# A change to a kernel

A Trainium2 kernel in Tile. Each change is traced through the code before it is run; then its result is given, and at the end why.

## The inputs

From the reference program:

~~~python
D_MODEL = 1024
BATCH = 1
SEQ = 256
DEPTH = 2
N_A_LAYERS = DEPTH // 2
N_B_LAYERS = DEPTH - N_A_LAYERS
N_SUBLAYERS = 3
GLA_HEADS = 4
GLA_DK = D_MODEL // 2 // GLA_HEADS
GLA_DV = D_MODEL // GLA_HEADS
GLA_GATE_RANK = 16
GLA_TAU = 16.0
GLA_CHUNK = 64
MLA_HEADS = 8
QK_NOPE = 128
QK_ROPE = 64
V_HEAD = 128
KV_LORA = 256
Q_LORA = 384
ROPE_THETA = 10000.0
Q_BLOCK = 128
D_FF = 2816
EPS = 1e-6
MAX_POS_OFFSET = 1024
kernel_name = 'gla_mla_yoco_hybrid'
_drawn_inputs = setup_inputs
def setup_inputs(seed: int = 0) -> dict:
    key = jax.random.key(seed)
    ks = jax.random.split(key, 24)
    D = D_MODEL
    f32 = jnp.float32
    def w(k, shape, fan_in):
        return jax.random.normal(k, shape, f32) * fan_in ** -0.5
    def gain(k, shape):
        return 1.0 + 0.1 * jax.random.normal(k, shape, f32)
    def bias(k, shape):
        return 0.01 * jax.random.normal(k, shape, f32)
    gla_in_cols = 2 * GLA_HEADS * GLA_DK + 2 * GLA_HEADS * GLA_DV + GLA_GATE_RANK
    offsets = jax.random.randint(ks[2], (BATCH, 1), 0, MAX_POS_OFFSET, dtype=jnp.int32)
    return {
        'x': jax.random.normal(ks[0], (BATCH, SEQ, D), f32),
        'c': jax.random.normal(ks[1], (BATCH, D), f32),
        'positions': offsets + jnp.arange(SEQ, dtype=jnp.int32)[None, :],
        'cond_w': w(ks[3], (DEPTH, D, 3 * N_SUBLAYERS * D), D),
        'cond_b': bias(ks[4], (DEPTH, 3 * N_SUBLAYERS * D)),
        'norm_g': gain(ks[5], (DEPTH, N_SUBLAYERS, 2, D)),
        'ffn_w_gu': w(ks[6], (DEPTH, 2, D, 2 * D_FF), D),
        'ffn_w_down': w(ks[7], (DEPTH, 2, D_FF, D), D_FF),
        'gla_w_in': w(ks[8], (N_A_LAYERS, D, gla_in_cols), D),
        'gla_w_gate_up': w(ks[9], (N_A_LAYERS, GLA_GATE_RANK, GLA_HEADS * GLA_DK), GLA_GATE_RANK),
        'gla_b_gate': 0.1 * jax.random.normal(ks[10], (N_A_LAYERS, GLA_HEADS * GLA_DK), f32),
        'gla_g_out': gain(ks[11], (N_A_LAYERS, GLA_DV)),
        'gla_w_out': w(ks[12], (N_A_LAYERS, GLA_HEADS * GLA_DV, D), GLA_HEADS * GLA_DV),
        'kv_g_in': gain(ks[13], (D,)),
        'kv_cond_w': w(ks[14], (D, 2 * D), D),
        'kv_cond_b': bias(ks[15], (2 * D,)),
        'mla_w_kv_a': w(ks[16], (D, KV_LORA + QK_ROPE), D),
        'mla_g_kv': gain(ks[17], (KV_LORA,)),
        'mla_w_kv_b': w(ks[18], (KV_LORA, MLA_HEADS * (QK_NOPE + V_HEAD)), KV_LORA),
        'mla_w_dq': w(ks[19], (N_B_LAYERS, D, Q_LORA), D),
        'mla_g_q': gain(ks[20], (N_B_LAYERS, Q_LORA)),
        'mla_w_uq': w(ks[21], (N_B_LAYERS, Q_LORA, MLA_HEADS * (QK_NOPE + QK_ROPE)), Q_LORA),
        'mla_w_out': w(ks[22], (N_B_LAYERS, MLA_HEADS * V_HEAD, D), MLA_HEADS * V_HEAD),
    }
def setup_inputs(seed=0):
    import zlib
    import numpy as np
    out = dict(_drawn_inputs(seed))
    spreads = {}
    factors = {'kv_cond_b': 8.0, 'mla_g_q': 4.422}
    for name, (base, spread) in spreads.items():
        noise = np.random.default_rng([zlib.crc32(name.encode()), seed]).standard_normal(out[name].shape)
        drawn = base * np.exp(spread * noise) if base else spread * noise
        out[name] = __import__('jax').numpy.asarray(drawn.astype(out[name].dtype))
    for name, factor in factors.items():
        out[name] = (out[name] * factor).astype(out[name].dtype)
    return out
~~~

## The kernel

This version passes the check below. Parts that the changes do not touch are left out, as marked.

~~~python
from contextlib import ExitStack
import heapq
import numpy as np
import concourse.bass as bass
import concourse.tile as tile
from concourse import mybir
from concourse._compat import with_exitstack
F32 = mybir.dt.float32
F32R = mybir.dt.float32r
BF16 = mybir.dt.bfloat16
U8 = mybir.dt.uint8
I32 = mybir.dt.int32
AF = mybir.ActivationFunctionType
ALU = mybir.AluOpType
AX = mybir.AxisListType
P = 128
D = 1024
KT = D // P
NFF = 11
EPS = 1e-6
NEG = -3.0e38
TAU = 16.0
FFN, GLA, MLA = 0, 1, 2
SUBS = [(0, 0, FFN), (0, 1, GLA), (0, 2, FFN), (1, 0, FFN), (1, 1, MLA), (1, 2, FFN)]
LAGS = [10.2799, 7.2443, 9.4799, 6.9606, 4.9599, -4.7389]
CAPS = [32, 28, 26, 31, 30, 31]
CHAIN = -2.2125
SPLIT = [-2.0349, 10.708, -3.7217, -4.1519, 3.4987, -4.2215]
LOAD = 4.1553
SPANS = [74.4236, 65.0, 142.1562, 97.1863, 50.9282, 86.2791]
COND = 18.33
KV_SHIFT = 12.14
AT_ONCE = -1000.0
OPENING = -940.0
PATIENCE = 0.405
NW, NRAW, NCRAW = 34, 4, 4
class Op:
    __slots__ = ("idx", "eng", "fn", "cost", "preds", "succ", "left", "ready", "key", "tiles", "first",
                 "start", "end", "cap", "urgent", "prev", "table", "banks")
class Order:
    LATENCY = {
        "dma": {"scalar": 2.0, "vector": 5.0, "tensor": 1.0},
        "tensor": {"tensor": 0.0, "scalar": 0.2, "vector": 0.2},
        "scalar": {"tensor": 0.27, "scalar": 0.15, "vector": 0.145},
        "vector": {"tensor": 0.256, "scalar": 0.17, "vector": 0.13, "gpsimd": 0.2},
        "gpsimd": {"vector": 0.06},
        "loads": {"vector": 3.0},
    }
    TABLE = {AF.Exp: 1, AF.Ln: 2, AF.Silu: 3, AF.Sin: 4}
    WRITES = ("out", "accum_out", "ap", "dst")
    def __init__(self, tc):
        self.tc, self.nc = tc, tc.nc
        self.ops = []
        self.h = 0
        self.pos = [0.0, 0.0]
        self.off = None
        self.at = None
        self.shift = 0.0
        self.sub = 0
        self.task = None
        self.cap = None
        self.along = self.queue = None
        self.last = {}
        self.hist = {}
        self.tags = {}
        self.tile_tag = {}
        self.tile_ops = {}
    def tile(self, pool, shape, dt, name, tag, bufs):
        t = pool.tile(list(shape), dt, name=name, tag=tag, bufs=bufs)
        self.tags[tag] = bufs
        self.tile_tag[t.tensor.name] = tag
        return t
    class Engine:
        def __init__(self, order, name):
            self.order, self.name = order, name
        def __getattr__(self, method):
            return lambda *args, **kw: self.order.note(self.name, method, args, kw)
    def engine(self, name):
        return Order.Engine(self, name)
    @staticmethod
    def region(ap):
        dims = list(ap.ap)
        step = dims[0][0]
        lo = ap.offset % step if step else ap.offset
        hi = lo + sum(s * (n - 1) for s, n in dims[1:] if s > 0) + 1
        p0 = ap.offset // step if step else 0
        if str(ap.space).endswith(bass.MemoryType.PSUM):
            lo, hi = lo // 512 * 512, -(-hi // 512) * 512
        return p0, p0 + dims[0][1], lo, hi
    def cost(self, eng, method, outs, ins, kw):
        o = outs[0]
        n = 1
        for d in o.shape[1:]:
            n *= d
        psum = any(str(i.space).endswith(bass.MemoryType.PSUM) for i in ins)
        if method == "dma_start":
            src = kw["in_"]
            return max(0.1, n * o.shape[0] * 4 / 360e3)
        if eng == "tensor":
            if method == "transpose":
                return 0.109
            if ins[0].dtype == F32R:
                return n / 2400.0 + 0.003 if n >= 256 else 0.213
            return max(n, 64) * 4 / 2400.0 + 0.005
        if eng == "scalar":
            ptr = sum(1 for k in ("scale", "bias") if isinstance(kw.get(k), bass.AP))
            return 0.833e-3 * n + (0.05 if psum else 0.092) + 0.093 * ptr + (0.09 if "accum_out" in kw else 0.0)
        if eng == "gpsimd":
            return (0.464 + 0.165 * (n - 1)) if kw.get("op") == ALU.pow else 0.05 + 1e-3 * n
        ptr = 0.06 if any(isinstance(kw.get(k), bass.AP) for k in ("scalar", "scalar1", "scalar2")) \
            and (method == "tensor_scalar" or not psum) and method != "tensor_tensor_reduce" else 0.0
        if method in ("tensor_copy", "tensor_scalar", "memset") and not psum \
                and not str(o.space).endswith(bass.MemoryType.PSUM) and n > 1:
            return 0.521e-3 * n + 0.068 + ptr
        if method == "tensor_reduce":
            n = 1
            for d in ins[0].shape[1:]:
                n *= d
        if psum and method in ("tensor_reduce", "tensor_tensor", "copy_predicated"):
            return 1.042e-3 * n + 0.068
        return 1.042e-3 * n + ptr + (0.125 if psum else 0.068) + (0.07 if method == "tensor_tensor_reduce" else 0.0)
    def note(self, eng, method, args, kw):
        nc = self.nc
        names = {"matmul": ("out", "lhsT", "rhs"), "memset": ("ap", "constant")}.get(method, ("out", "in_"))
        kw = dict(zip(names, args), **kw)
        outs = [v for k, v in kw.items() if k in self.WRITES and isinstance(v, bass.AP)]
        ins = [v for k, v in kw.items() if k not in self.WRITES and isinstance(v, bass.AP)]
        op = Op()
        op.idx = len(self.ops)
        op.eng = {"sync": "dma", "gpsimd": "loads"}[eng] if method == "dma_start" else eng
        op.fn = lambda: getattr(getattr(nc, eng), method)(**kw)
        op.table = self.TABLE.get(kw.get("func")) if eng == "scalar" else None
        op.cost = self.cost(eng, method, outs, ins, kw)
        h = self.h
        if self.at is not None:
            op.key = self.at
        else:
            op.key = self.pos[h] + LAGS[self.sub] * h + self.shift
            if eng == "tensor":
                self.pos[h] += op.cost
        if self.off is not None:
            op.key += self.off
        elif op.eng in ("dma", "loads"):
            op.key += LOAD
        elif eng != "tensor":
            op.key += CHAIN
        op.urgent = self.off is None or self.off == AT_ONCE
        op.cap = self.cap
        op.preds, op.tiles, op.first, op.prev, op.banks = {}, [], [], None, set()
        seen = set()
        for aps, write in ((ins, False), (outs, True)):
            for ap in aps:
                if str(ap.space).endswith(bass.MemoryType.DRAM):
                    continue
                name = ap.tensor.name
                r = self.region(ap)
                if eng != "tensor" and str(ap.space).endswith(bass.MemoryType.PSUM):
                    op.banks.update((name, b) for b in range(r[2], r[3], 512))
                hist = self.hist.setdefault(name, [])
                keep = []
                for e in hist:
                    (q, qr, qw) = e
                    if qr[0] < r[1] and r[0] < qr[1] and qr[2] < r[3] and r[2] < qr[3] and q is not op:
                        if write or qw:
                            op.preds[q.idx] = q
                        if write and r[0] <= qr[0] and qr[1] <= r[1] and r[2] <= qr[2] and qr[3] <= r[3]:
                            continue
                    keep.append(e)
                keep.append((op, r, write))
                self.hist[name] = keep
                if name in self.tile_tag and name not in seen:
                    seen.add(name)
                    if name not in self.tile_ops:
                        self.tile_ops[name] = 0
                        op.first.append(name)
                    self.tile_ops[name] += 1
                    op.tiles.append(name)
        if self.along is not None:
            self.tile_ops[self.along] = 0
            op.first.append(self.along)
        if method == "memset" and outs[0].tensor.name in self.tile_tag and self.ops:
            q = self.ops[-1]
            op.preds[q.idx] = q
        if self.queue is not None:
            q = self.last.get(self.queue)
            if q is not None:
                op.preds.setdefault(q.idx, q)
                op.prev = q
            self.last[self.queue] = op
        op.succ = []
        for q in op.preds.values():
            q.succ.append(op)
        op.left = len(op.preds)
        op.ready = 0.0
        self.ops.append(op)
    @staticmethod
    def latency(a, b):
        if b.eng in ("dma", "loads"):
            return 1.25
        if a.eng == "dma" and a.key < OPENING:
            return 1.0
        return Order.LATENCY[a.eng].get(b.eng, 0.2)
    def issue(self):
        engines = ("tensor", "scalar", "vector", "gpsimd", "dma", "loads")
        free = dict.fromkeys(engines, 0.0)
        pending = {e: [] for e in engines}
        avail = {e: [] for e in engines}
        slots = {t: [0.0] * n for t, n in self.tags.items()}
        wait = {t: [] for t in self.tags}
        left = dict(self.tile_ops)
        last = dict.fromkeys(left, 0.0)
        for op in self.ops:
            if op.left == 0:
                heapq.heappush(pending[op.eng], (0.0, op.key, op.idx, op))
        order = []
        table = None
        bank = {}
        while True:
            best = None
            for e in engines:
# ... lines 221 to 224 left out
                else:
                    continue
                if best is None or t < best[0]:
                    best = (t, e)
            if best is None:
                break
            t, e = best
            while pending[e] and pending[e][0][0] <= t + 1e-9:
                _, k, i, op = heapq.heappop(pending[e])
                heapq.heappush(avail[e], (k, i, op))
            if not avail[e]:
                continue
            free[e] = t
# ... lines 238 to 240 left out
            for n in op.first:
                tag = self.tile_tag[n]
                need[tag] = need.get(tag, 0) + 1
            for tag, c in need.items():
                s = slots[tag]
                c += max(0, self.tags[tag] - op.cap) if op.cap is not None and tag == "w" else 0
                if len(s) < c:
                    blocked = (tag, None)
# ... lines 249 to 252 left out
            if blocked:
                if blocked[1] is None:
                    wait[blocked[0]].append(op)
                else:
                    heapq.heappush(pending[e], (blocked[1], k, i, op))
                continue
            after = 0.0
            for b in op.banks:
                q = bank.get(b)
                if q is not None and q.eng != e:
                    after = max(after, q.end + self.latency(q, op))
            if after > t + 1e-9:
                heapq.heappush(pending[e], (after, k, i, op))
                continue
            if op.cost > 0.5 and not op.urgent:
                soon = [p for p in pending[e] if p[3].urgent and p[0] <= t + PATIENCE]
                if soon:
                    heapq.heappush(avail[e], (k, i, op))
# ... lines 271 to 273 left out
            for n in op.first:
                slots[self.tile_tag[n]].pop(0)
            if op.table is not None and op.table != table:
                table, t = op.table, t + 1.28
            op.start, op.end = t, t + op.cost
            free[e] = op.end
            for b in op.banks:
                bank[b] = op
            order.append(op)
            for n in op.tiles:
                left[n] -= 1
                tag = self.tile_tag[n]
                first = 1.25 if tag in ("raw", "craw") else 0.27
                last[n] = max(last[n], op.end + (2.0 if e == "dma" else first))
                if left[n] == 0:
                    tag = self.tile_tag[n]
                    slots[tag].append(last[n])
                    slots[tag].sort()
                    for w in wait[tag]:
                        heapq.heappush(pending[w.eng], (max(w.ready, last[n]), w.key, w.idx, w))
                    wait[tag] = []
            for q in op.succ:
                q.left -= 1
                q.ready = max(q.ready, op.end + (0.0 if q.prev is op else self.latency(op, q)))
                if q.left == 0:
                    heapq.heappush(pending[q.eng], (q.ready, q.key, q.idx, q))
        if len(order) != len(self.ops):
            stuck = {t: len(w) for t, w in wait.items() if w}
            raise RuntimeError(f"no order: {len(order)} of {len(self.ops)} issued, waiting {stuck} at {t:.1f}")
        order.sort(key=lambda o: (o.start, o.idx))
        place = {o.idx: i for i, o in enumerate(order)}
        assert all(place[i] < place[o.idx] for o in order for i in o.preds)
        self.end = max(o.end for o in order)
        prev = {}
        for op in order:
            ins = op.fn().ins
            for tag in {self.tile_tag[n] for n in op.first}:
                if tag in prev and prev[tag].engine != ins.engine:
                    self.tc.add_manual_dep(
# ... lines 313 to 316 left out
class Pair:
    def __init__(self, banks):
        self.banks = banks
    def __getitem__(self, at):
        rows, cols = at
        n = cols.start // 512
        return self.banks[n][rows, cols.start - 512 * n:cols.stop - 512 * n]
def _cody_waite():
    two_pi = 2.0 * np.pi
    parts, rest = [], two_pi
    for _ in range(3):
        m, e = np.frexp(rest)
        part = np.ldexp(np.floor(m * 256.0) / 256.0, e)
        parts.append(float(np.float32(part)))
        rest -= part
    parts.append(float(np.float32(rest)))
    return parts
@with_exitstack
def trunk_kernel(ctx: ExitStack, tc: tile.TileContext, a: dict, out: bass.AP):
    order = Order(tc)
    class nc:
        vector, scalar, tensor = order.engine("vector"), order.engine("scalar"), order.engine("tensor")
        gpsimd, sync = order.engine("gpsimd"), order.engine("sync")
    PSUM = bass.MemoryType.PSUM
    const = ctx.enter_context(tc.tile_pool(name="const", bufs=1))
    pool = ctx.enter_context(tc.tile_pool(name="pool", bufs=1))
    small = ctx.enter_context(tc.tile_pool(name="small", bufs=8))
    psum = ctx.enter_context(tc.tile_pool(name="psum", bufs=2, space=PSUM))
    def wtile(name, dt=F32, shape=(P, 1024)):
        return order.tile(pool, shape, dt, name, "w", NW)
    def raw_tile(tag="raw", bufs=NRAW):
        return order.tile(pool, [P, 1024], F32, tag, tag, bufs)
    def yt():
        return Pair([order.tile(psum, [P, 512], F32, "y", f"y{order.h}", 2) for _ in range(2)])
    def ut():
        return order.tile(psum, [P, 512], F32, "u", f"u{order.h}", 1)
    def tt():
        return order.tile(psum, [P, 512], F32, "t", f"t{order.h}", 1)
    def st(n=8, name="st"):
        return order.tile(small, [P, n], F32, name, f"s{n}", 12)
    warm = const.tile([P, 8], F32, name="warm")
    nc.vector.memset(warm, 0.0)
    nc.scalar.activation(out=warm, in_=warm, func=AF.Silu)
    order.at = -2000.0
    x_sb = [const.tile([P, D], F32, name=f"x{h}") for h in range(2)]
    cact = const.tile([P, D], F32, name="cact")
    crow = const.tile([8, P], F32, name="crow")
    nc.sync.dma_start(out=crow, in_=a["c"].rearrange("o (k p) -> (o k) p", k=8))
    nc.sync.dma_start(out=x_sb[0], in_=a["x"][0])
    NCOL = a["cols"].shape[1]
    cols = const.tile([P, NCOL], F32, name="cols")
    for o, n in ((0, 24), (144, 16)):
        nc.gpsimd.dma_start(out=cols[:, o:o + n], in_=a["cols"][:, o:o + n])
    order.at = -900.0
    for o, n in ((24, 120), (160, NCOL - 160)):
        nc.sync.dma_start(out=cols[:, o:o + n], in_=a["cols"][:, o:o + n])
    order.at = None
    for o in [72 * l + 24 * b + 8 for l in range(2) for b in range(3)] + [248]:
        nc.vector.tensor_scalar(out=cols[:, o:o + 8], in0=cols[:, o:o + 8], scalar1=1.0, scalar2=None, op0=ALU.add)
    C_CB, C_NG, C_KB, C_KG, C_GO, C_GQ, C_GKV = 0, 144, 240, 256, 264, 266, 269
    ident = const.tile([P, P], F32, name="ident")
    nc.gpsimd.memset(ident, 1.0)
    nc.gpsimd.affine_select(out=ident, in_=ident, pattern=[[-1, P]], compare_op=ALU.is_equal,
                            fill=0.0, base=0, channel_multiplier=1)
    junks = [const.tile([P, D], BF16, name=f"junk{i}") for i in range(2)]
    mhalf = const.tile([P, 8], F32, name="mhalf")
    nc.gpsimd.memset(mhalf, -0.5)
    epsilon = const.tile([P, 1], F32, name="epsilon")
    nc.vector.memset(epsilon, EPS)
    def busy(t, n):
        for i in range(n):
            nc.tensor.matmul(t[:, i % 4 * P:(i % 4 + 1) * P], ident, ident, start=True, stop=True)
    t = tt()
    busy(t, 6)
    nc.tensor.transpose(out=t[:, 0:8], in_=crow, identity=ident[0:8, 0:8])
    ccol = const.tile([P, 8], F32, name="ccol")
    nc.scalar.activation(out=ccol, in_=t[:, 0:8], func=AF.Silu)
    for b in range(2):
        t = tt() if b == 0 else ut()
        for i in range(4):
            c = 4 * b + i
            nc.tensor.transpose(out=t[:, i * P:(i + 1) * P], in_=ccol[:, c:c + 1].broadcast_to([P, P]), identity=ident)
        nc.scalar.copy(out=cact[:, b * 512:(b + 1) * 512], in_=t)
    busy(yt().banks[0], 5)
    L = {}
    def late_constants():
        tril = L["tril"] = const.tile([P, P], F32, name="tril")
        after = L["after"] = const.tile([P, P], F32, name="after")
        ind = L["ind"] = const.tile([P, 2], F32, name="ind")
        nc.gpsimd.memset(tril, 1.0)
        nc.gpsimd.affine_select(out=tril, in_=tril, pattern=[[1, P]], compare_op=ALU.is_ge,
                                fill=0.0, base=0, channel_multiplier=-1)
        nc.gpsimd.memset(tril[0:64, 64:128], 0.0)
        nc.gpsimd.memset(after, 1.0)
        nc.gpsimd.affine_select(out=after, in_=after, pattern=[[-1, P]], compare_op=ALU.is_gt,
                                fill=0.0, base=0, channel_multiplier=1)
        nc.gpsimd.memset(after[64:128, 0:64], 0.0)
        nc.gpsimd.memset(ind, 0.0)
        nc.gpsimd.memset(ind[0:64, 0:1], 1.0)
        nc.gpsimd.memset(ind[64:128, 1:2], 1.0)
        for name, m in (("tril_r", tril), ("after_r", after)):
            L[name] = const.tile([P, P], F32R, name=name)
            nc.vector.tensor_copy(out=L[name], in_=m)
        keep = L["keep"] = const.tile([P, 4, P], U8, name="keep")
        for h in range(4):
            nc.vector.tensor_copy(out=keep[:, h, :], in_=tril)
        causal = L["causal"] = const.tile([P, P], F32, name="causal")
        nc.gpsimd.memset(causal, 0.0)
        nc.gpsimd.affine_select(out=causal, in_=causal, pattern=[[-1, P]], compare_op=ALU.is_ge,
                                fill=NEG, base=0, channel_multiplier=1)
        wgate = L["wgate"] = const.tile([P, 512], F32, name="wgate")
        nc.gpsimd.memset(wgate, 0.0)
        nc.sync.dma_start(out=wgate[0:17, :], in_=a["gate_w"])
    cos_sb, sin_sb = [], []
    def rope_tables():
        invf = const.tile([P, 32], F32, name="invf")
        nc.sync.dma_start(out=invf, in_=a["inv_freq"].to_broadcast([P, 32]))
        c1, c2, c3, c4 = _cody_waite()
        magic = 12582912.0
        big = 4096.0
        for h in range(2):
            pi = st(1, "posi").bitcast(I32)
            nc.sync.dma_start(out=pi, in_=a["pos"][h])
            pf = st(1, "posf")
            nc.vector.tensor_copy(out=pf, in_=pi)
            r = const.tile([P, 32], F32, name=f"rot{h}")
            nc.vector.tensor_scalar(out=r, in0=invf, scalar1=pf, scalar2=None, op0=ALU.mult)
            k = const.tile([P, 32], F32, name=f"rotk{h}")
            for mul in (big, 1.0):
                nc.vector.tensor_scalar(out=k, in0=r, scalar1=float(1.0 / (2.0 * np.pi * mul)),
                                        scalar2=magic, op0=ALU.mult, op1=ALU.add)
                nc.vector.tensor_scalar(out=k, in0=k, scalar1=magic, scalar2=None, op0=ALU.subtract)
                for cc in (c1, c2, c3, c4):
                    nc.vector.scalar_tensor_tensor(out=r, in0=k, scalar=-cc * mul, in1=r,
                                                   op0=ALU.mult, op1=ALU.add)
            pi_f = float(np.nextafter(np.float32(np.pi), np.float32(0)))
            nc.vector.tensor_scalar(out=r, in0=r, scalar1=pi_f, scalar2=-pi_f, op0=ALU.min, op1=ALU.max)
            sn = const.tile([P, 32], F32, name=f"sin{h}")
            cs = const.tile([P, 32], F32, name=f"cos{h}")
            nc.scalar.activation(out=sn, in_=r, func=AF.Sin)
            nc.scalar.activation(out=k, in_=r, func=AF.Abs)
            nc.vector.tensor_scalar(out=k, in0=k, scalar1=-1.0, scalar2=float(np.pi / 2),
                                    op0=ALU.mult, op1=ALU.add)
            nc.scalar.activation(out=cs, in_=k, func=AF.Sin)
            cos_sb.append(cs)
            sin_sb.append(sn)
    cache = {}
    def split(src, width, name):
        hi = wtile(f"{name}h", F32R, (P, width))
        lo = wtile(f"{name}l", F32R, (P, width))
        order.off, order.cap = SPLIT[order.sub], CAPS[order.sub]
        order.along, order.queue = lo.tensor.name, "split"
        nc.scalar.copy(out=hi, in_=src)
        order.along = order.queue = None
        nc.vector.tensor_tensor(out=lo, in0=src, in1=hi, op=ALU.subtract)
        order.off = order.cap = None
        return hi, lo
    def weights(key, src, widths):
        if key not in cache:
            got = []
            for t, w in enumerate(widths):
                raw = raw_tile()
                order.queue = "load"
                nc.sync.dma_start(out=raw[:, :w], in_=src[t])
                order.queue = None
                got.append(split(raw[:, :w], w, "w"))
            cache[key] = got
        return cache.pop(key) if order.h else cache[key]
    def mm3(dst, xh, xl, wh, wl, first, last):
        nc.tensor.matmul(dst, xh, wh, start=first, stop=False)
        nc.tensor.matmul(dst, xh, wl, start=False, stop=False)
        nc.tensor.matmul(dst, xl, wh, start=False, stop=last)
    mods = {}
    ready = {}
    def cond_pair(key, src, dests, first=None):
        if key not in mods:
            mods[key] = const.tile([P, 16 if key == "kv" else 24], F32, name=f"mods_{key}")
        for t, (dc, bc) in enumerate(dests):
            v = raw_tile("craw", NCRAW)
            was = order.at
            if first is not None:
                order.at = first + t
            nc.sync.dma_start(out=v, in_=src[t])
            order.at = was
            nc.vector.tensor_tensor_reduce(out=v, in0=v, in1=cact, scale=1.0, scalar=cols[:, bc:bc + 1],
                                           op0=ALU.mult, op1=ALU.add, accum_out=mods[key][:, dc:dc + 1])
    def times_gain(key, j, n, g):
        m = mods[key][:, 8 + j:8 + j + n]
        nc.vector.tensor_tensor(out=m, in0=m, in1=cols[:, g + j:g + j + n], op=ALU.mult)
    def cond_ss(s):
        layer, sub, _ = SUBS[s]
        o = C_CB + layer * 72 + sub * 24
        g = C_NG + (layer * 3 + sub) * 16
        for j in range(8):
            yield lambda j=j: cond_pair(s, a["cond"][layer, sub * 12 + j], [(j, o + j), (8 + j, o + 8 + j)])
        def fin():
            times_gain(s, 0, 8, g)
            ready[("ss", s)] = (mods[s][:, 8:16], mods[s][:, 0:8])
        yield fin
    def cond_kv():
        for j in range(8):
            yield lambda j=j: cond_pair("kv", a["kv_cond"][j], [(j, C_KB + j), (8 + j, C_KB + 8 + j)])
        def fin():
            times_gain("kv", 0, 8, C_KG)
            ready["kv"] = (mods["kv"][:, 8:16], mods["kv"][:, 0:8])
        yield fin
# ... lines 523 to 545 left out
    def conditioning(tasks, span):
        start = order.pos[0]
        for i, task in enumerate(tasks):
            order.at, order.off = start + span * i / len(tasks), COND
            order.task = (start, i / len(tasks))
            task()
        order.task = None
        order.at = order.off = None
    def rstd(dst, ss, n=1):
        v = st(n, "var")
        nc.vector.tensor_scalar(out=v, in0=ss, scalar1=EPS, scalar2=None, op0=ALU.add)
        nc.gpsimd.tensor_tensor(out=dst, in0=v, in1=mhalf[:, :n], op=ALU.pow)
    def x_rstd(x):
        s2 = st(2, "ss2")
        for n in range(2):
            c = slice(n * 512, (n + 1) * 512)
            nc.scalar.activation(out=junks[order.h][:, c], in_=x[:, c], func=AF.Square, scale=1.0 / 32.0,
                                 accum_out=s2[:, n:n + 1])
        v = st(1, "var")
        nc.vector.tensor_scalar(out=v, in0=s2[:, 0:1], scalar1=s2[:, 1:2], scalar2=EPS, op0=ALU.add, op1=ALU.add)
        r = st(1, "rs")
        nc.gpsimd.tensor_tensor(out=r, in0=v, in1=mhalf[:, :1], op=ALU.pow)
        return r
    def post(h, y, gp, dst=None):
# ... lines 570 to 575 left out
        for n in range(2):
            c = slice(n * 512, (n + 1) * 512)
            nc.vector.scalar_tensor_tensor(out=x[:, c], in0=z[:, c], scalar=r, in1=x[:, c],
                                           op0=ALU.mult, op1=ALU.add)
            if dst is not None:
                nc.sync.dma_start(out=dst[:, c], in_=x[:, c])
    HL = 2
    XS = 2
    HI = [0, 1]
    def to_hilo(src32, hi, lo, act=False):
        if act:
            nc.scalar.copy(out=hi, in_=src32)
        else:
            nc.vector.tensor_copy(out=hi, in_=src32)
        nc.vector.tensor_tensor(out=lo, in0=src32, in1=hi, op=ALU.subtract)
    def pre(h, mod, keep=False):
# ... lines 592 to 601 left out
        for b in range(2):
            t = tt() if b == 0 else ut()
            for i in range(4):
                c = 4 * b + i
                nc.tensor.transpose(out=t[:, i * P:(i + 1) * P], in_=xs[:, c * P:(c + 1) * P], identity=ident)
            for i in range(4):
                c = 4 * b + i
                if b == 0:
                    nc.scalar.activation(out=h32[:, c, :], in_=t[:, i * P:(i + 1) * P], func=AF.Identity,
                                         scale=sc[:, c:c + 1], bias=sh[:, c:c + 1])
                else:
# ... lines 613 to 622 left out
    def transposed(src, n, hi, lo, gain=None):
        for b in range((n + 3) // 4):
            cs = range(4 * b, min(4 * b + 4, n))
            t = tt()
            for i, c in enumerate(cs):
                nc.tensor.transpose(out=t[:, i * P:(i + 1) * P], in_=src[:, c * P:(c + 1) * P], identity=ident)
            if gain is None:
                w = len(cs) * P
                nc.scalar.copy(out=hi[:, 4 * b:4 * b + len(cs), :], in_=t[:, :w])
                nc.vector.tensor_tensor(out=lo[:, 4 * b:4 * b + len(cs), :], in0=t[:, :w],
                                        in1=hi[:, 4 * b:4 * b + len(cs), :], op=ALU.subtract)
            else:
                for i, c in enumerate(cs):
                    nc.scalar.activation(out=hi[:, c, :], in_=t[:, i * P:(i + 1) * P], func=AF.Copy,
                                         scale=gain(c))
                    nc.vector.scalar_tensor_tensor(out=lo[:, c, :], in0=t[:, i * P:(i + 1) * P],
                                                   scalar=gain(c), in1=hi[:, c, :],
                                                   op0=ALU.mult, op1=ALU.subtract)
    def project_out(key, name, src_hi, src_lo, y):
        for j in range(4):
            ws = weights((key, j), a[name][j], [1024, 1024])
            for t in range(2):
                k = 2 * j + t
                for n in range(2):
                    c = slice(n * 512, (n + 1) * 512)
                    mm3(y[:, c], src_hi[:, k, :], src_lo[:, k, :], ws[t][0][:, c], ws[t][1][:, c],
                        k == 0, k == KT - 1)
    NS = 4
    first = {}
    class Sides:
        def __init__(self, tiles, h):
            self.tiles, self.h = tiles, h
        def __getitem__(self, at):
            k = at[1]
            return self.tiles[k // 4][:, k % 4, self.h, :]
    def start():
        o = C_CB
        both = (P, 4, 2, P)
        xT = [wtile("xT", F32, both) for _ in range(2)]
        def normed(h):
            order.h = h
            xs = wtile("xs")
            v, r = st(1, "var"), st(1, "rs")
            order.at = (-600.0, -580.0)[h]
            nc.vector.tensor_tensor_reduce(out=xs, in0=x_sb[h], in1=x_sb[h], scale=1.0 / D, scalar=epsilon,
                                           op0=ALU.mult, op1=ALU.add, accum_out=v)
            nc.gpsimd.tensor_tensor(out=r, in0=v, in1=mhalf[:, :1], op=ALU.pow)
            for b in range(2):
                c = slice(b * 512, (b + 1) * 512)
                if h == 0:
                    nc.scalar.activation(out=xs[:, c], in_=x_sb[h][:, c], func=AF.Copy, scale=r)
                else:
                    nc.vector.tensor_scalar(out=xs[:, c], in0=x_sb[h][:, c], scalar1=r, scalar2=None, op0=ALU.mult)
            order.at = None
            for b in range(2):
                t = tt() if b == 0 else ut()
                for i in range(4):
                    c = 4 * b + i
                    nc.tensor.transpose(out=t[:, i * P:(i + 1) * P], in_=xs[:, c * P:(c + 1) * P], identity=ident)
                order.at = (-595.0, -575.0)[h]
                nc.scalar.copy(out=xT[b][:, :, h, :], in_=t.rearrange("p (i k) -> p i k", i=4))
                order.at = None
            order.h = 0
        hi = [wtile("hhi", F32R, both) for _ in range(2)]
        lo = [wtile("hlo", F32R, both) for _ in range(2)]
        h32 = [wtile("h32", F32, both) for _ in range(2)]
        hh = [(Sides(hi, h), Sides(lo, h)) for h in range(2)]
        us = []
        m = None
        for k in range(KT):
            if k == 0:
                normed(0)
                order.at = -590.0
            cond_pair(0, a["cond"][0, k], [(k, o + k), (8 + k, o + 8 + k)], -1000.0 + 10 * k)
            times_gain(0, k, 1, C_NG)
            order.at = None
            w = []
            for p in range(2):
                raw = raw_tile()
                order.queue = "load"
                order.at = -1000.0 + 10 * k + 4 + p
                nc.sync.dma_start(out=raw, in_=a["w_start"][k, p])
                order.queue = None
                order.at = (-574.0, -560.0)[p] if k == 0 else None
                w.append(split(raw, 1024, "w"))
                order.at = None
            if k == 0:
                order.at = -995.5
                nc.sync.dma_start(out=x_sb[1], in_=a["x"][1])
                order.at = None
                normed(1)
                for h in range(2):
                    order.h = h
                    y = yt()
                    us.append([ut(), tt(), y.banks[0], y.banks[1]])
                order.h = 0
                order.pos[1] = order.pos[0]
                m = mods[0]
            b, e = k // 4, k % 4
            for h in range(2):
# ... lines 723 to 725 left out
                for dst in (hi, h32):
                    nc.scalar.activation(out=dst[b][:, e, h], in_=xT[b][:, e, h], func=AF.Identity,
                                         scale=m[:, 8 + k:9 + k], bias=m[:, k:k + 1])
                nc.vector.tensor_tensor(out=lo[b][:, e, h], in0=h32[b][:, e, h], in1=hi[b][:, e, h],
# ... lines 730 to 744 left out
    def gated(u, sg=None):
        if sg is None:
            sg = order.tile(pool, [P, 256], F32, "sg", "sg", 3)
        nc.scalar.activation(out=sg, in_=u[:, 0:256], func=AF.Silu)
        nc.vector.tensor_tensor(out=sg, in0=u[:, 256:512], in1=sg, op=ALU.mult)
        return sg
    def ffn(h, s, hh):
        layer, sub, _ = SUBS[s]
        f = 0 if sub == 0 else 1
        hi, lo = hh
        y = yt()
        def down(j, sg):
            ghi = order.tile(pool, [P, 2, P], F32R, "ghi", "ghi", 2)
            glo = order.tile(pool, [P, 2, P], F32R, "glo", "glo", 2)
            transposed(sg, 2, ghi, glo)
            ws = weights(("dn", s, j), a["w_dn"][(layer * 2 + f) * NFF + j], [1024, 1024])
            for n in range(2):
                for t in range(2):
                    c = slice(n * 512, (n + 1) * 512)
                    mm3(y[:, c], ghi[:, t, :], glo[:, t, :], ws[t][0][:, c], ws[t][1][:, c],
                        j == 0 and t == 0, j == NFF - 1 and t == 1)
        due = []
        for j in range(NFF):
            if (h, j) in first:
                due.append((j, first.pop((h, j))))
            else:
                u = ut()
                for q in range(2):
                    ws = weights(("gu", s, j, q), a["w_gu"][((layer * 2 + f) * NFF + j) * 2 + q], [1024, 1024])
                    for t in range(2):
                        wh = ws[t][0].rearrange("p (k n) -> p k n", k=2)
                        wl = ws[t][1].rearrange("p (k n) -> p k n", k=2)
                        for e in range(2):
                            k = q * 4 + t * 2 + e
                            mm3(u, hi[:, k, :], lo[:, k, :], wh[:, e, :], wl[:, e, :], k == 0, k == KT - 1)
                due.append((j, gated(u)))
            while len(due) > 1 or due and j == NFF - 1:
                down(*due.pop(0))
        return y
    states = {}
    def gla(h, s, hh):
        hi, lo = hh
        def column(idx, widths_k, n):
            u = ut()
            k = 0
            for pi, piece in enumerate(a["gla_in"][idx]):
                ws = weights(("gin", idx, pi), piece, [kk * n for kk in widths_k[pi]])
                for (wh, wl), kk in zip(ws, widths_k[pi]):
                    wh = wh.rearrange("p (k n) -> p k n", k=kk)
                    wl = wl.rearrange("p (k n) -> p k n", k=kk)
                    for e in range(kk):
                        mm3(u[:, :n], hi[:, k, :], lo[:, k, :], wh[:, e, :], wl[:, e, :], k == 0, k == KT - 1)
                        k += 1
            return u
# ... lines 799 to 801 left out
        gl = order.tile(small, [P, P], F32, "gl", "gl", 2)
# ... lines 803 to 810 left out
        glT = order.tile(small, [P, P], F32, "glT", "glT", 2)
        nc.vector.tensor_copy(out=glT, in_=t[:, 0:P])
        z = tt()
        nc.tensor.matmul(z, glT, L["wgate"], start=True, stop=True)
# ... lines 815 to 829 left out
        def summed(dst, mask):
            nc.tensor.matmul(dst, mask, lah, start=True, stop=False)
            nc.tensor.matmul(dst, mask, lal, start=False, stop=True)
# ... lines 833 to 843 left out
            nc.tensor.matmul(dec_ps[:, 2 * hd:2 * hd + 2], la[:, hd * P:(hd + 1) * P], L["ind"], start=True, stop=True)
# ... lines 845 to 929 left out
    def rope(dst, src, cs, sn, nh):
        cb = cs.rearrange("p (o d) -> p o d", o=1).broadcast_to([P, nh, 32])
        sb = sn.rearrange("p (o d) -> p o d", o=1).broadcast_to([P, nh, 32])
        t = wtile("rt", F32, (P, 2, nh, 32))
        x1, x2 = src[:, :, 0:32], src[:, :, 32:64]
        nc.vector.tensor_tensor(out=dst[:, :, 0:32], in0=x1, in1=cb, op=ALU.mult)
        nc.vector.tensor_tensor(out=t[:, 0], in0=x2, in1=sb, op=ALU.mult)
        nc.vector.tensor_tensor(out=dst[:, :, 32:64], in0=x1, in1=sb, op=ALU.mult)
        nc.vector.tensor_tensor(out=t[:, 1], in0=x2, in1=cb, op=ALU.mult)
        nc.vector.tensor_tensor(out=dst[:, :, 0:32], in0=dst[:, :, 0:32], in1=t[:, 0], op=ALU.subtract)
        nc.vector.tensor_tensor(out=dst[:, :, 32:64], in0=dst[:, :, 32:64], in1=t[:, 1], op=ALU.add)
    def mla_kv(h, xn):
# ... lines 942 to 953 left out
        kvs["krT", h] = const.tile([P, 2, P], F32, name=f"krT{h}")
# ... lines 955 to 1001 left out
    def mla(h, s, hh):
# ... lines 1003 to 1019 left out
        r = st(1, "rsq")
        nc.gpsimd.tensor_tensor(out=r, in0=v1, in1=mhalf[:, :1], op=ALU.pow)
        nc.vector.tensor_scalar(out=cq, in0=cq, scalar1=r, scalar2=None, op0=ALU.mult)
        qhi = wtile("qhi", F32R, (P, 3, P))
        qlo = wtile("qlo", F32R, (P, 3, P))
        transposed(cq, 3, qhi, qlo, gain=lambda c: cols[:, C_GQ + c:C_GQ + c + 1])
        qn_ps = yt()
        for k in range(3):
            ws = weights(("uqn", k), [a["uq_n"][k]], [1024])
# ... lines 1029 to 1047 left out
        for b in range(2):
            t = tt()
            for i in range(4):
                nc.tensor.transpose(out=t[:, i * P:(i + 1) * P], in_=qn[:, (4 * b + i) * P:(4 * b + i + 1) * P],
                                    identity=ident)
            nc.scalar.copy(out=qT[:, 4 * b:4 * b + 4, :], in_=t)
        t = tt()
        for i in range(4):
            nc.tensor.transpose(out=t[:, i * P:(i + 1) * P], in_=qr[:, 1, i * P:(i + 1) * P], identity=ident)
        nc.scalar.copy(out=qrT, in_=t)
        ohi, olo = wtile("ahi", F32R, (P, 8, P)), wtile("alo", F32R, (P, 8, P))
        nb = h + 1
        for g in range(2):
            pr = wtile("pr", F32, (P, 4, nk))
            for gg in range(nb):
# ... lines 1063 to 1079 left out
                for i in range(per):
                    nc.scalar.activation(out=pr[:, gg * per + i, :], in_=sv[:, i, :], func=AF.Exp, scale=scale,
                                         bias=mx[:, i:i + 1], accum_out=sm[:, i:i + 1])
                nc.vector.reciprocal(out=sm[:, :per], in_=sm[:, :per])
# ... lines 1084 to 1087 left out
            for kb in range(nb):
                t = tt()
                for i in range(4):
                    nc.tensor.transpose(out=t[:, i * P:(i + 1) * P], in_=pr[:, i, kb * P:(kb + 1) * P], identity=ident)
                nc.scalar.copy(out=pT[:, kb], in_=t)
            o = tt()
            for i in range(4):
                hd = 4 * g + i
                for kb in range(nb):
                    nc.tensor.matmul(o[:, i * P:(i + 1) * P], kvs["v", kb][:, hd * P:(hd + 1) * P], pT[:, kb, i, :],
                                     start=(kb == 0), stop=(kb == nb - 1))
            nc.scalar.copy(out=ohi[:, 4 * g:4 * g + 4, :], in_=o)
            nc.vector.tensor_tensor(out=olo[:, 4 * g:4 * g + 4, :], in0=o, in1=ohi[:, 4 * g:4 * g + 4, :],
                                    op=ALU.subtract)
        y = yt()
        project_out("mout", "mla_out", ohi, olo, y)
        return y
    def half(h):
        order.h = h
        for s, (layer, sub, kind) in enumerate(SUBS):
            order.sub = s
            if h == 0:
                tasks = list(cond_gate(s))
                if s + 1 < len(SUBS):
                    tasks += cond_ss(s + 1)
                if s == 3:
                    tasks += cond_kv()
                conditioning(tasks, SPANS[s])
                if s == 0:
                    late_constants()
                if s == 2:
                    rope_tables()
            if s == 0:
                hh = begin[h]
            else:
                hh, xn = pre(h, ready[("ss", s)], s == 3)
                if s == 3:
                    kv_x = xn
            if kind == MLA:
                order.shift = KV_SHIFT
                mla_kv(h, kv_x)
                order.shift = 0.0
            y = {FFN: ffn, GLA: gla, MLA: mla}[kind](h, s, hh)
            post(h, y, ready[("gp", s)], out[h] if s == len(SUBS) - 1 else None)
    begin = start()
    half(0)
    half(1)
    order.issue()
def _pieces(w, kts, col0, n):
    k = w.shape[0] // P
    v = w[:, col0:col0 + n].reshape(k, P, n).transpose(1, 0, 2)
    res, o = [], 0
    for kk in kts:
        res.append(np.ascontiguousarray(v[:, o:o + kk]).reshape(P, kk * n))
        o += kk
    return res
def _halves(v):
    return np.ascontiguousarray(np.swapaxes(v.reshape(*v.shape[:-1], 2, 1024), -2, -3))
def _layout(i):
    L = {}
# ... lines 1148 to 1159 left out
    def col(v):
        return np.asarray(v).reshape(-1, P).T
    L["cols"] = np.ascontiguousarray(np.concatenate(
        [col(i["cond_b"]), col(i["norm_g"]), col(i["kv_cond_b"]), col(i["kv_g_in"]), col(i["gla_g_out"]),
         col(i["mla_g_q"]), col(i["mla_g_kv"])], axis=1))
# ... lines 1165 to 1191 left out
def kernel(**inputs):
    import concourse.bacc as bacc
    from concourse.bass_utils import run_bass_kernel_spmd
    L = _layout({k: np.asarray(v) for k, v in inputs.items()})
    nc = bacc.Bacc("TRN2", target_bir_lowering=False, num_devices=1)
    arrays, a = {}, {}
    for name, v in L.items():
        arrays[f"in_{name}"] = v
        a[name] = nc.dram_tensor(f"in_{name}", v.shape, mybir.dt.from_np(v.dtype), kind="ExternalInput").ap()
    out = nc.dram_tensor("out", (2, P, D), F32, kind="ExternalOutput").ap()
# ... lines 1202 to 1211 left out
~~~

## The check

Each version is built for the chip and then run in the instruction-level simulator with its race detector on. The run must end, and the outputs must be finite and agree with the reference within bounds. A version can fail by a data race, a semaphore race, a deadlock, NaN or inf, wrong values, a read of memory that it has not written, or a refusal by the build. The simulator fills memory that was never written with NaN and refuses most reads of bytes that still belong to an earlier tile. Tile gives a tile its slot at its first write; tiles of one tag take their slots in the order in which the code first writes them, while other ready work may be reordered; a deadlock over slots is found when the kernel is built. The race detector takes semaphore waits and drains, with what follows from them, as order. Queue order serves between TensorE's matmuls and transposes, except in the row-tile case below; on another engine it does not order a compute instruction's write after an earlier compute instruction's read, whatever the distance. It also counts as data races, when nothing orders them, two engines on one PSUM bank and 32-partition quadrant, reads included; two matmuls from different row tiles of one tiling mode into one bank and quadrant; and two Pool instructions in which different Q7 cores both read or both write the same 16 partitions, the cores being counted from each operand's start partition. A wait on an engine's compute instruction covers its earlier compute instructions. Most reads of SBUF or PSUM bytes last written under another tensor's name are refused, padding included.

## Change 1, to the kernel above

~~~diff
--- before.py
+++ after.py
@@ -31,6 +31,7 @@
 COND = 18.33
 KV_SHIFT = 12.14
 AT_ONCE = -1000.0
+BUSY = [2, 1, 5, 9]
 OPENING = -940.0
 PATIENCE = 0.405
 NW, NRAW, NCRAW = 34, 4, 4
@@ -59,7 +60,7 @@
         self.sub = 0
         self.task = None
         self.cap = None
-        self.along = self.queue = None
+        self.along = self.queue = self.after = self.after_eng = None
         self.last = {}
         self.hist = {}
         self.tags = {}
@@ -181,6 +182,8 @@
         if method == "memset" and outs[0].tensor.name in self.tile_tag and self.ops:
             q = self.ops[-1]
             op.preds[q.idx] = q
+        if self.after is not None and eng == self.after_eng:
+            op.preds.setdefault(self.after.idx, self.after)
         if self.queue is not None:
             q = self.last.get(self.queue)
             if q is not None:
@@ -357,7 +360,12 @@
     warm = const.tile([P, 8], F32, name="warm")
     nc.vector.memset(warm, 0.0)
     nc.scalar.activation(out=warm, in_=warm, func=AF.Silu)
+    ident = const.tile([P, P], F32, name="ident")
     order.at = -2000.0
+    nc.gpsimd.memset(ident, 1.0)
+    nc.gpsimd.affine_select(out=ident, in_=ident, pattern=[[-1, P]], compare_op=ALU.is_equal,
+                            fill=0.0, base=0, channel_multiplier=1)
+    made = order.ops[-1]
     x_sb = [const.tile([P, D], F32, name=f"x{h}") for h in range(2)]
     cact = const.tile([P, D], F32, name="cact")
     crow = const.tile([8, P], F32, name="crow")
@@ -365,8 +373,10 @@
     nc.sync.dma_start(out=x_sb[0], in_=a["x"][0])
     NCOL = a["cols"].shape[1]
     cols = const.tile([P, NCOL], F32, name="cols")
+    order.after, order.after_eng = made, "gpsimd"
     for o, n in ((0, 24), (144, 16)):
         nc.gpsimd.dma_start(out=cols[:, o:o + n], in_=a["cols"][:, o:o + n])
+    order.after = None
     order.at = -900.0
     for o, n in ((24, 120), (160, NCOL - 160)):
         nc.sync.dma_start(out=cols[:, o:o + n], in_=a["cols"][:, o:o + n])
@@ -374,10 +384,6 @@
     for o in [72 * l + 24 * b + 8 for l in range(2) for b in range(3)] + [248]:
         nc.vector.tensor_scalar(out=cols[:, o:o + 8], in0=cols[:, o:o + 8], scalar1=1.0, scalar2=None, op0=ALU.add)
     C_CB, C_NG, C_KB, C_KG, C_GO, C_GQ, C_GKV = 0, 144, 240, 256, 264, 266, 269
-    ident = const.tile([P, P], F32, name="ident")
-    nc.gpsimd.memset(ident, 1.0)
-    nc.gpsimd.affine_select(out=ident, in_=ident, pattern=[[-1, P]], compare_op=ALU.is_equal,
-                            fill=0.0, base=0, channel_multiplier=1)
     junks = [const.tile([P, D], BF16, name=f"junk{i}") for i in range(2)]
     mhalf = const.tile([P, 8], F32, name="mhalf")
     nc.gpsimd.memset(mhalf, -0.5)
@@ -387,17 +393,18 @@
         for i in range(n):
             nc.tensor.matmul(t[:, i % 4 * P:(i % 4 + 1) * P], ident, ident, start=True, stop=True)
     t = tt()
-    busy(t, 6)
+    busy(t, BUSY[0])
     nc.tensor.transpose(out=t[:, 0:8], in_=crow, identity=ident[0:8, 0:8])
     ccol = const.tile([P, 8], F32, name="ccol")
     nc.scalar.activation(out=ccol, in_=t[:, 0:8], func=AF.Silu)
+    busy(yt().banks[0], BUSY[1])
     for b in range(2):
         t = tt() if b == 0 else ut()
         for i in range(4):
             c = 4 * b + i
             nc.tensor.transpose(out=t[:, i * P:(i + 1) * P], in_=ccol[:, c:c + 1].broadcast_to([P, P]), identity=ident)
         nc.scalar.copy(out=cact[:, b * 512:(b + 1) * 512], in_=t)
-    busy(yt().banks[0], 5)
+    busy(yt().banks[0], BUSY[2])
     L = {}
     def late_constants():
         tril = L["tril"] = const.tile([P, P], F32, name="tril")
@@ -655,6 +662,7 @@
         def __getitem__(self, at):
             k = at[1]
             return self.tiles[k // 4][:, k % 4, self.h, :]
+    powers = []
     def start():
         o = C_CB
         both = (P, 4, 2, P)
@@ -667,6 +675,7 @@
             nc.vector.tensor_tensor_reduce(out=xs, in0=x_sb[h], in1=x_sb[h], scale=1.0 / D, scalar=epsilon,
                                            op0=ALU.mult, op1=ALU.add, accum_out=v)
             nc.gpsimd.tensor_tensor(out=r, in0=v, in1=mhalf[:, :1], op=ALU.pow)
+            powers.append(order.ops[-1])
             for b in range(2):
                 c = slice(b * 512, (b + 1) * 512)
                 if h == 0:
@@ -692,6 +701,7 @@
         for k in range(KT):
             if k == 0:
                 normed(0)
+                busy(yt().banks[0], BUSY[3])
                 order.at = -590.0
             cond_pair(0, a["cond"][0, k], [(k, o + k), (8 + k, o + 8 + k)], -1000.0 + 10 * k)
             times_gain(0, k, 1, C_NG)
@@ -1114,7 +1124,9 @@
                     tasks += cond_kv()
                 conditioning(tasks, SPANS[s])
                 if s == 0:
-                    late_constants()
+                    order.after, order.after_eng = powers[1], "vector"
+                late_constants()
+                order.after = None
                 if s == 2:
                     rope_tables()
             if s == 0:
~~~

### Trace

1. Hunks in order.
- `BUSY = [2, 1, 5, 9]`: counts for warm-up matmuls.
- `Order.__init__`: new fields `after`, `after_eng`, both None.
- `note`: adds `self.after` as a predecessor for ops whose `eng == after_eng`; touches only the kernel's own ordering.
- `ident` creation (GpSimd memset, affine_select) moves ahead under `order.at = -2000.0`; `made` is the affine_select.
- The two GpSimd DMAs into `cols` get `made` as predecessor.
- Old `ident` block removed.
- `busy` count 6 becomes 2 on a `t0` tile; a new `yt()` with 1 matmul; the last one stays 5. PSUM tag `y0`, 2 slots.
- `powers` list, filled in `normed`.
- New `busy(yt().banks[0], 9)` after `normed(0)`, tag `y0`.
- `late_constants()` leaves `if s == 0:`; only the setting of `after` stays inside.

2. `ident`. Is it written before its first read? memset, then affine_select, then the `busy` matmuls in program order; `note` records read-after-write through `hist`. The removed block carried no waits of its own. `made` has `op.eng == "gpsimd"`, and for a successor of kind "loads" `latency` returns 1.25 at its first line, so no table lookup fails. No cycle: `ident` does not depend on `cols`. The new GpSimd neighbours are the memset/affine_select pair on the same tile, same start partition, followed by DMA issues on other tensors; `mhalf` memset is independent.

3. The `after` edge. The test uses `eng`, the caller's name "gpsimd", so the `cols` DMAs match. It is set before `op.left = len(op.preds)`, so counts are consistent. `order.after = None` closes the window.

4. Busy tiles. `busy(t, 2)` writes columns 0:256 of the `t0` tile with start=True; the transpose then overwrites columns 0:8, and the Silu reads only `t[:, 0:8]`, which the transpose wrote. With n = 9, `i % 4` gives column blocks 0,1,2,3,0,1,2,3,0, all within 512 columns of one bank, fp32 SBUF operands, all full 128-row tiles, so TensorE queue order suffices.

5. Slots of `y0`. Each `yt()` makes two tiles but only `banks[0]` is written; the unwritten one never enters `tile_ops` and takes no slot, as Tile gives a slot at first write. Three busy tiles now use `y0` (1, 5, 9 matmuls), each released after its own last matmul, with no reader. They depend only on `ident`. The later `y = yt()` for h = 0 needs both slots and holds them until `gated` reads. Could the 9-matmul tile be ordered after those and stall? It would merely wait in the model until a slot frees; its key is `pos[0]` before the start matmuls, and it is ready once `ident` exists. No cycle arises, since nothing depends on it.

6. `powers`. `normed(0)` and `normed(1)` each append the pow op, so `powers[1]` exists before `half(0)`. At s == 0 the Vector copies in `late_constants` wait in the model for the pow of half 1, which depends on `x_sb[1]` and `mhalf` only. `LATENCY["gpsimd"]["vector"]` is 0.06. No cycle.

7. Indentation of `late_constants()`. It now sits under `if h == 0:` at the level of `if s == 0:`, so it runs for s = 0, 1, 2, 3, 4, 5: six calls. Each call makes fresh `const.tile` objects and rebinds `L`. Per call and partition: tril 512 B, after 512, ind 8, tril_r 512, after_r 512, keep 512, causal 512, wgate 2048, about 5.1 KiB. The `const` pool has `bufs=1`, and no tag is passed; the default tag follows the name, as it does for the list-built `x0`, `x1` with `name=f"x{h}"`, which must be separate slots. Tiles named "tril" in all six calls therefore share one slot, and space does not grow. Were the tags distinct, five extra sets add about 25.6 KiB to a budget holding 34×4 + 8×4 = 168 KiB of `w`/`raw`/`craw` plus 8 KiB x, 4 cact, 4 junks, 7 sg/ghi/glo, 5 constants: about 196 KiB before the omitted tiles, and 208 KiB would be exceeded. That branch ends in a refusal for space.

8. Who uses which version, with one slot per name. Trace order is `half(0)` wholly, then `half(1)`. Version 0 (s = 0, FFN): no reader beyond internal copies. Version 1: read by `gla` of half 0 (`L["wgate"]`, `L["ind"]`, masks). Versions 2, 3: unread. Version 4: `causal` for `mla` of half 0 (the use is in lines left out). Version 5: read by all of half 1, namely `nc.tensor.matmul(z, glT, L["wgate"], ...)` and `L["ind"]` at s = 1.

9. How `Order` sees them. These tiles are not in `tile_tag`, so `issue` models no slot for them. If tensor names are made unique, the six sets have no predecessors and are emitted early: GpSimd memsets have `left == 0` and are issued whenever GpSimd is free, within the first tens of microseconds. Emission to Tile is `order` sorted by start. Then Tile sees wgate version 1, 2, ..., 5 first written early in one slot. Version 2's memset must wait for the release of version 1, that is for the GLA matmul of half 0. First writes follow code order, so version 5 comes after version 1's release, and for `causal` after version 4's release in `mla` of half 0.

10. Is there a cycle? Half 1's `gla` needs wgate, ind, tril_r, after_r, keep version 5. These need half 0's `gla` readers finished. Half 0 streams weights through tag `w`, and `weights` caches them until half 1 pops them: a split tile is released only after half 1 reads it. There are 34 slots, capped at `CAPS[1] = 28` for splits. In `gla`, half 0's last reader of the masks lies after most of its input projections. The GLA input is 1024 × 3088 fp32: about 24 raw tiles of 1024 columns, each split into hi and lo, about 48 `w` tiles, more than 34. Half 0 cannot finish its projections unless half 1 consumes earlier ones, and tiles of tag `w` are first written in the emitted order, which interleaves half 1's own work tiles about 7 µs behind (`LAGS[1]`). Half 1's gate matmul `z` is printed early in `gla`, and its `summed` and decay steps need version 5 of the masks. Half 0's `keep` use lies in lines 845 to 929, left out, so the exact position cannot be read; if it follows the later projections, half 0 waits for `w` slots, half 1 waits for version 5, and version 5 waits for half 0.

11. If instead the tensor names repeat, `hist` merges versions by name: half 1's reads depend on version 5's writes, which follow half 0's reads, `causal` not included in the GLA chain. The same cycle then appears inside `issue`, ending at `raise RuntimeError("no order: ...")`, a stall over slots found at build.

12. Weighing. Steps 2 to 6 close on printed lines. The fault is the six-fold `late_constants()`: under shared one-slot tags, half 1's GLA is chained behind half 0's last mask read, against a `w` ring smaller than the GLA weights, which points to a slot deadlock at build; distinct tags would give a space refusal, the less likely branch; a pass needs half 0's mask reads to end before the ring fills. The forecast is a deadlock found at build.

Verdict before the run: it deadlocks (chance of passing: 22 in 100).

### Result

The version deadlocked.

~~~text
DeadlockException: Deadlock detected!
Tile tril_450 (needed by I-2156, InstMemset from kernel.py::132) is waiting for a slot of tag 'tril' (without tag= or offset=, a tile's tag is its name) of pool 'const' (bufs=1); all of that tag's slots are held by tril_211.
Tile after_451 (needed by I-2160, InstMemset from kernel.py::132) is waiting for a slot of tag 'after' (without tag= or offset=, a tile's tag is its name) of pool 'const' (bufs=1); all of that tag's slots are held by after_212.
Tile wgate_457 (needed by I-2178, InstMemset from kernel.py::132) is waiting for a slot of tag 'wgate' (without tag= or offset=, a tile's tag is its name) of pool 'const' (bufs=1); all of that tag's slots are held by wgate_218.
Tile ind_644 (needed by I-2201, InstMemset from kernel.py::132) is waiting for a slot of tag 'ind' (without tag= or offset=, a tile's tag is its name) of pool 'const' (bufs=1); all of that tag's slots are held by ind_452.
Tile causal_1451 (needed by I-2298, InstMemset from kernel.py::132) is waiting for a slot of tag 'causal' (without tag= or offset=, a tile's tag is its name) of pool 'const' (bufs=1); all of that tag's slots are held by causal_1287.
Tile craw_133 (needed by I-2321, InstDMACopy from kernel.py::132) is waiting for a slot of tag 'craw' (without tag= or offset=, a tile's tag is its name) of pool 'pool' (bufs=4); all of that tag's slots are held by craw_104, craw_105, craw_125, craw_126.
If the tiles on a line above must be live at the same time, raise bufs= for their tag or give some of them another tag.
  line 1218, in kernel: with tile.TileContext(nc) as tc:
~~~

## Trying a fix

Steps 7 and 12 found it: `late_constants()` runs six times. In the message, `tril_450`, `after_451` and `wgate_457` wait for `tril_211`, `after_212` and `wgate_218` in pool `const` (bufs=1). The repair must restore a single call, with the `powers[1]` window kept around it.

~~~diff
--- before.py
+++ after.py
@@ -1126,6 +1126,6 @@
                 if s == 0:
                     order.after, order.after_eng = powers[1], "vector"
-                late_constants()
-                order.after = None
+                    late_constants()
+                    order.after = None
                 if s == 2:
                     rope_tables()
~~~

With both lines back under `if s == 0:`, each constant has one tile and no second claimant for its slot, so the listed waits on `const` vanish and `craw_133` should follow. The new edge, the earlier `ident` and the busy tiles remain; they form no cycle on printed lines. A remaining risk is a different emitted order meeting slots or banks in left-out lines, which weighs little. Chance of passing: 88 in 100.

The patched version passed the check.

The run confirms the cause and the forecast. The patch cures the fault for the check by restoring one call, with the `powers[1]` edge, the earlier `ident` and the busy tiles kept; it gives up nothing the change set out to add, only the five repeated calls. It does not prove those other hunks one by one, since no run tested them alone, and the patched version was not run on a chip.

## Why change 1 failed

The deciding rule is in the message: without `tag=` or `offset=` a tile's tag is its name, so in `const` with `bufs=1` a repeated name must wait for its predecessor's release. These tiles bypass `order.tile`, so `issue` models no slot for them, and their opening memsets can be emitted ahead of the earlier set's readers. The message names each waiting tile and its holder; it does not print which later instruction keeps each holder live, nor what ties the `craw_133` wait to the `const` tiles. Before the change `if s == 0:` ran the call once, so no name came twice.

On a chip. The build stops while the instructions are being ordered, so no program exists and nothing reaches a chip.

The trace in hindsight. Steps 7 and 9 decided it: six calls, one slot per name, no slot model in `issue`. Three slips did not affect the outcome: step 7's sizes sum to 5128 B, which is 5.0 KiB a set and 25.0 KiB for five, not 5.1 and 25.6; the pow of step 6 also depends on `epsilon`, through `v`; and step 9's "no predecessors" holds for the opening memsets of the six sets, not for the first set's Vector copies, which carry the `powers[1]` edge of step 6. Step 12 rests the deadlock on step 10's `w` ring, which the message does not bear out. Step 10 guessed a cycle through tag `w` and half 1's need of version 5, resting on left-out `gla` lines; the message names no `w` tile and shows the stall already at the second `tril` and at a `craw` tile. The result settles that the tag is the name, so the space branch of step 7 falls. Tensor names are unique, so the `RuntimeError` of step 11 did not fire; Tile raised the deadlock. The patched version changed only the number of calls and passed, which agrees with steps 2 to 6 finding no fault in the rest of the change.

To carry over. When an edit changes how often a call that creates named tiles runs, count the runs. Tiles without `tag=` or `offset=` that repeat a name in one SBUF or PSUM pool share the `bufs` slots of that name, and a first write beyond them waits for the release of an earlier tile. Check that no such release needs work that cannot go ahead before the waiting write, above all when the kernel's own ordering does not track those tiles.
